# A change to a kernel

A Trainium2 kernel in Tile. Each change is traced through the code before it is run; then its result is given, and at the end why.

## The inputs

From the reference program:

~~~python
D_MODEL = 1024
BATCH = 1
SEQ = 256
DEPTH = 2
GRID_W = 64
N_EVEN = (DEPTH + 1) // 2
N_ODD = DEPTH // 2
D_FF = 4 * D_MODEL
NORM_EPS = 1e-6
SSD_HEAD_DIM = 64
SSD_WIDTH = D_MODEL
SSD_HEADS = SSD_WIDTH // SSD_HEAD_DIM
SSD_GROUPS = 2
SSD_STATE = 128
SSD_CONV = 5
SSD_CHUNK = 128
SSD_CONV_CH = SSD_WIDTH + 2 * SSD_GROUPS * SSD_STATE
NA_HEAD_DIM = 64
NA_WIDTH = D_MODEL
NA_HEADS = NA_WIDTH // NA_HEAD_DIM
NA_KH_MAX = 8
NA_KW = 16
AB_IN = SSD_WIDTH + SSD_CONV_CH + 2 * SSD_HEADS + 3 * NA_WIDTH
AB_MIX = SSD_WIDTH + NA_WIDTH
ML_HEADS = 8
ML_DV = 2 * D_MODEL // ML_HEADS
ML_DK = ML_DV // 2
ML_CHUNK = 128
ML_WIDTH = ML_HEADS * ML_DV
ML_QK = ML_HEADS * ML_DK
ML_IN = 2 * ML_QK + 2 * ML_WIDTH + 4 * ML_HEADS
kernel_name = "hybrid_ssd_natten_mlstm_encoder"
_first_inputs = setup_inputs
_narrow_inputs = setup_inputs
~~~

The reference program's inputs, by name, type and shape:

~~~text
x: float32 [1, 256, 1024]
c: float32 [1, 1024]
ada_w: float32 [2, 1024, 6144]
ada_b: float32 [2, 6144]
norm_g: float32 [2, 4, 1024]
mlp_w1: float32 [2, 1024, 4096]
mlp_w2: float32 [2, 4096, 1024]
ab_w_in: float32 [1, 1024, 5664]
ab_conv_w: float32 [1, 5, 1536]
ab_conv_b: float32 [1, 1536]
ab_dt_bias: float32 [1, 2, 16]
ab_a_log: float32 [1, 2, 16]
ab_d_skip: float32 [1, 16]
ab_ssd_norm: float32 [1, 1024]
ab_rpb: float32 [1, 16, 15, 31]
ab_w_out: float32 [1, 2048, 1024]
ml_w_in: float32 [1, 1024, 6176]
ml_gate_b: float32 [1, 4, 8]
ml_head_norm: float32 [1, 2048]
ml_w_out: float32 [1, 2048, 1024]
~~~

## The kernel

This version passes the check below. Parts that the changes do not touch are left out, as marked.

~~~python
from collections import deque
from contextlib import ExitStack
import numpy as np
import concourse.bass as bass
import concourse.tile as tile
from concourse import mybir
from concourse._compat import with_exitstack
F32 = mybir.dt.float32
F32R = mybir.dt.float32r
BF16 = mybir.dt.bfloat16
AF = mybir.ActivationFunctionType
ALU = mybir.AluOpType
AX = mybir.AxisListType
PSUM = bass.MemoryType.PSUM
P = 128
D = 1024
KT = D // P
NT = 2
SEQ = 256
EPS = 1e-6
NEG = -1.0e30
RAW_BUFS = 3
SPLIT_AHEAD = 2
# ... lines 24 to 29 stand in the diff
        self.nc = tc.nc
        self.io = io
        pool = lambda name, bufs, **kw: ctx.enter_context(tc.tile_pool(name=name, bufs=bufs, **kw))
        self.const = pool("const", 1)
        self.rawp = pool("rawp", RAW_BUFS)
        self.whp = pool("whp", SPLIT_BUFS)
        self.wlp = pool("wlp", SPLIT_BUFS)
        self.big = pool("big", 1)
        self.tmp = pool("tmp", 2)
        self.acc = pool("acc", 4, space=PSUM)
        self.sd = pool("sd", 2, space=PSUM)
# ... lines 41 to 44 left out
        self.qb = deque()
# ... lines 46 to 52 left out
            return self.sd.tile([P, 512], F32, name="sd")
# ... lines 54 to 57 left out
    def step(q):
        while q:
            try:
                next(q[0])
                return
            except StopIteration:
                q.popleft()
    def adv(self, n):
        for _ in range(n):
            self.step(self.qa)
            self.step(self.qb)
    def drain(self):
        while self.qa or self.qb:
            self.adv(1)
    def drain_a(self):
        while self.qa:
            self.step(self.qa)
    def slab(self, ap, nh=2, hw=1024, bufs=None, ada=None):
        self.slabs.append((ap, nh, hw, bufs, ada))
        self.count += 1 if ada else nh
    def event(self, fn, keys=(), side=0):
        self.events.append((fn, tuple(keys), side, self.count))
    def w(self, ap, fn, side=1, nh=2, hw=1024):
        n = len(self.slabs)
        base = self.count
        self.slab(ap, nh, hw)
        total = self.count
        for h in range(nh):
            self.count = base + h + 1
            self.event(lambda part, h=h: fn(h, *part[0]), [(n, h)], side)
        self.count = total
# ... lines 89 to 95 left out
        self.slab(ap, ada=fn)
    def call(self, fn):
        self.event(lambda parts: fn())
    def run(self):
# ... lines 100 to 103 left out
        def load():
            while queue and len(raws) < RAW_BUFS:
# ... lines 106 to 111 left out
        def prep(n, h):
# ... lines 113 to 120 left out
            if bufs:
                if h == 0:
                    wide[n] = [self.big.tile([P, 2048], F32R, name=b) for b in bufs]
                wh, wl = (v[:, h * hw:(h + 1) * hw] for v in wide[n])
            else:
                wh = self.whp.tile([P, 1024], F32R, name="wh")[:, :hw]
                wl = self.wlp.tile([P, 1024], F32R, name="wl")[:, :hw]
            src = raw[:, h * hw:(h + 1) * hw]
            with self.tc.high_priority(PREP_LEAD):
                nc.scalar.copy(out=wh, in_=src)
                nc.vector.tensor_tensor(out=wl, in0=src, in1=wh.bitcast(F32), op=ALU.subtract)
# ... lines 132 to 136 left out
        for fn, keys, side, need in self.events:
            while done < len(order) and done < need + SPLIT_AHEAD:
# ... lines 139 to 143 left out
    def mm_ws(self, out, wh, wl, xh, xl, nk=KT):
# ... lines 145 to 159 left out
    def setup(self):
        nc, io, const = self.nc, self.io, self.const
        def vec(name, shape, src):
            t = const.tile(shape, F32, name=name)
            self.late.append((t, src))
# ... lines 165 to 167 left out
        self.x = const.tile([P, NT, D], F32, name="x")
        xv = io["x"].rearrange("(t p) d -> p t d", p=P)
        for t in range(NT):
            self.late.append((self.x[:, t, :], xv[:, t, :]))
# ... lines 172 to 181 left out
        th = const.tile([P, KT], F32, name="cth")
        nc.scalar.activation(out=th, in_=self.cT, func=AF.Tanh, scale=0.5)
        nc.vector.scalar_tensor_tensor(out=th, in0=th, scalar=1.0, in1=self.cT, op0=ALU.add, op1=ALU.mult)
        self.cond = const.tile([P, KT], F32, name="cond")
        nc.vector.tensor_scalar(out=self.cond, in0=th, scalar1=0.5, scalar2=None, op0=ALU.mult)
        ones = const.tile([P, P], F32, name="ones")
        nc.vector.memset(ones, 1.0)
        self.nhalf = const.tile([P, 2], F32, name="nhalf")
        nc.vector.memset(self.nhalf, -0.5)
        def mask(name, cm, pat, cmp):
            m = const.tile([P, P], F32, name=name)
            nc.gpsimd.affine_select(out=m, in_=ones, pattern=[[pat, P]], base=0, channel_multiplier=cm,
                                    compare_op=cmp, fill=0.0)
            return m
        self.ident = mask("ident", 1, -1, ALU.is_equal)
        self.m_le = mask("m_le", -1, 1, ALU.is_ge)
        self.m_ge = mask("m_ge", 1, -1, ALU.is_ge)
        self.m_gt = mask("m_gt", 1, -1, ALU.is_gt)
        self.m_lt = mask("m_lt", -1, 1, ALU.is_gt)
        self.ones = ones
        self.onesr = const.tile([P, P], F32R, name="onesr")
        nc.vector.tensor_copy(out=self.onesr, in_=ones)
        pick = const.tile([48, 16], F32, name="pick")
        nc.vector.memset(pick, 0.0)
        for r in (0, 32):
            nc.gpsimd.affine_select(out=pick[r:r + 16], in_=pick[r:r + 16], pattern=[[-1, 16]], base=0,
# ... lines 208 to 213 stand in the diff
    def load_late(self):
        for t, src in self.late:
            self.nc.sync.dma_start(out=t, in_=src)
        self.late = []
    def setup_late(self):
        nc = self.nc
        self.load_late()
        nc.vector.tensor_scalar(out=self.convw, in0=self.convw, scalar1=0.5, scalar2=None, op0=ALU.mult)
        nc.vector.tensor_scalar(out=self.convb, in0=self.convb, scalar1=0.5, scalar2=None, op0=ALU.mult)
        nc.scalar.activation(out=self.nea, in_=self.nea, func=AF.Exp)
        nc.vector.tensor_scalar(out=self.nea, in0=self.nea, scalar1=-1.0, scalar2=None, op0=ALU.mult)
    def row_parts(self, hi_lo, rows, src):
        nc = self.nc
        nc.vector.tensor_copy(out=hi_lo[0:rows], in_=src)
        nc.vector.tensor_tensor(out=hi_lo[32:32 + rows], in0=src, in1=hi_lo[0:rows].bitcast(F32), op=ALU.subtract)
    def add_ada(self, layer, j, where):
        st = {}
        def slab(s):
            def fn(raw):
                nc = self.nc
                if s == 0:
                    acc = st["acc"] = self.tmp.tile([P, D], F32, name="ada", bufs=1)
                    nc.gpsimd.memset(acc, 0.0)
                    nc.scalar.dma_start(out=acc[0:1, :], in_=self.io["ada_b"][layer, j])
                    if j % 3:
                        st["g"] = self.tmp.tile([P, D], F32, name="bc", bufs=1)
# ... lines 240 to 242 left out
                for q in range(2):
                    col = self.cond[:, 2 * s + q:2 * s + q + 1]
                    nc.vector.scalar_tensor_tensor(out=acc, in0=raw[:, q * D:(q + 1) * D], scalar=col, in1=acc,
                                                   op0=ALU.mult, op1=ALU.add)
# ... lines 247 to 249 left out
        for s in range(4):
            where.append((self.io["ada_w"][layer, j, s], slab(s)))
    def ada_end(self, layer, j, acc, g):
        nc = self.nc
        out = self.tmp.tile([P, D], F32, name=("shift", "scale", "gate")[j % 3], bufs=1)
        for q in range(2):
# ... lines 256 to 258 left out
            nc.scalar.copy(out=hi, in_=acc[:, sl])
            nc.vector.tensor_tensor(out=lo, in0=acc[:, sl], in1=hi.bitcast(F32), op=ALU.subtract)
# ... lines 261 to 263 left out
            if j % 3 == 0:
                nc.scalar.copy(out=out[:, sl], in_=ps)
            elif j % 3 == 1:
                nc.vector.scalar_tensor_tensor(out=out[:, sl], in0=ps, scalar=1.0, in1=g[:, sl],
                                               op0=ALU.add, op1=ALU.mult)
# ... lines 269 to 275 left out
        def a(n=1):
            for _ in range(n):
                if q:
                    self.ada(*q.popleft())
        return a
    def squares(self, views):
        nc = self.nc
        ss = self.tmp.tile([P, 2], F32, name="ss", bufs=4)
        for i, v in enumerate(views):
            junk = self.tmp.tile([P, 512], BF16, name="junk", bufs=1)
            nc.scalar.activation(out=junk, in_=v, func=AF.Square, scale=1.0 / 32.0, accum_out=ss[:, i:i + 1])
        return ss
    def rstd_of(self, ss):
        nc = self.nc
        r = self.tmp.tile([P, 1], F32, name="rstd", bufs=4)
        nc.vector.tensor_scalar(out=r, in0=ss[:, 0:1], scalar1=ss[:, 1:2], scalar2=EPS, op0=ALU.add, op1=ALU.add)
        nc.gpsimd.tensor_tensor(out=r, in0=r, in1=self.nhalf[:, 0:1], op=ALU.pow)
        return r
    def sub_end(self, t, banks, out=None):
# ... lines 295 to 297 left out
        ss = self.squares(banks)
# ... lines 299 to 301 left out
        r = self.rstd_of(ss)
        for q in range(2):
            nc.vector.scalar_tensor_tensor(out=x[q], in0=m[q], scalar=r, in1=x[q], op0=ALU.mult, op1=ALU.add)
# ... lines 305 to 308 left out
        ss = self.squares(x)
        for q in range(2):
            nc.vector.tensor_tensor(out=m[q], in0=x[q], in1=self.mod[1][:, hs[q]], op=ALU.mult)
        r = self.rstd_of(ss)
        if t == 0:
            self.hh = self.big.tile([P, KT, SEQ], F32R, name="hh")
            self.hl = self.big.tile([P, KT, SEQ], F32R, name="hl")
        for q in range(2):
            nc.vector.scalar_tensor_tensor(out=m[q], in0=m[q], scalar=r, in1=self.mod[0][:, hs[q]],
                                           op0=ALU.mult, op1=ALU.add)
            ps = self.bank()
            for k in range(4):
                nc.tensor.transpose(out=ps[:, k * P:(k + 1) * P], in_=m[q][:, k * P:(k + 1) * P],
                                    identity=self.ident)
            dst = (slice(None), slice(4 * q, 4 * q + 4), slice(t * P, (t + 1) * P))
            self.split_t(ps.rearrange("p (k t) -> p k t", k=4), self.hh[dst], self.hl[dst])
    def split_t(self, src, hi, lo, scale=None):
        nc = self.nc
        if scale is None:
# ... lines 328 to 348 left out
    def start(self):
        nc, io = self.nc, self.io
        def begin():
# ... lines 352 to 354 left out
            self.xn = self.big.tile([P, NT, D], F32, name="xt")
            for t in range(NT):
                xt = self.x[:, t, :]
# ... lines 358 to 362 left out
            zf = self.tmp.tile([P, 512], F32, name="s2", bufs=3)
# ... lines 364 to 369 left out
        def block(kt):
            def fn(raw):
# ... lines 372 to 374 left out
                for k in range(1, KT - START_PE):
                    nc.vector.scalar_tensor_tensor(out=acc, in0=raw[:, k * 256:(k + 1) * 256],
                                                   scalar=self.cond[:, k:k + 1], in1=acc, op0=ALU.mult, op1=ALU.add)
# ... lines 378 to 384 left out
                for t in range(NT):
                    nc.tensor.transpose(out=ps[:, (t + 2) * P:(t + 3) * P], in_=self.xn[:, t, kt * P:(kt + 1) * P],
                                        identity=self.ident)
                col = self.tmp.tile([P, 2], F32, name="adcol")
                nc.vector.tensor_tensor(out=col, in0=ps[:, 0:2], in1=self.ab_f[:, :, kt], op=ALU.add)
                nc.vector.scalar_tensor_tensor(out=col[:, 1:2], in0=col[:, 1:2], scalar=1.0,
                                               in1=self.ng_f[:, kt:kt + 1], op0=ALU.add, op1=ALU.mult)
                hf = self.tmp.tile([P, SEQ], F32, name="s2", bufs=3)
                nc.vector.tensor_scalar(out=hf, in0=ps[:, 256:512], scalar1=col[:, 1:2], scalar2=col[:, 0:1],
                                        op0=ALU.mult, op1=ALU.add)
                self.split_t(hf, self.hh[:, kt, :], self.hl[:, kt, :])
            return fn
        def prod(kt):
            def fn(h, wh, wl):
# ... lines 399 to 407 left out
                if kt == KT - 1:
                    for m in range(6):
                        ct = 6 * h + m
                        xc = self.xc[h][:, m, :]
                        nc.scalar.copy(out=xc[:, 2:258],
                                       in_=self.cbk[ct // 2][:, (ct % 2) * 256:(ct % 2 + 1) * 256])
                        self.qa.append(self.conv_side(ct, xc))
            return fn
        begin()
        for kt in range(KT):
            self.ada(io["ada_first"][kt], block(kt))
            if kt == 2:
                self.call(self.setup_late)
            self.w(io["w_xbc"][kt], prod(kt), 0, 2, 768)
        def mid():
            self.only_sd = False
            self.xt = self.big.tile([P, NT, D], F32, name="xt")
            self.bT = self.big.tile([P, 2, SEQ], F32, name="bT")
            self.cTT = self.big.tile([P, 2, SEQ], F32, name="cTT")
            self.bt = self.big.tile([P, NT, 2, P], F32, name="bt")
        self.call(mid)
    def small_unit(self, name, side):
        nc = self.nc
        def fn(h, wh, wl):
            ps = self.abank()
            self.mm_ws(ps[:, :256], wh, wl, self.hh, self.hl)
            v = self.tmp.tile([32, SEQ], F32, name="s2", bufs=3)
            nc.scalar.copy(out=v, in_=ps[0:32, :256])
            ps = self.bank()
            for t in range(NT):
                nc.tensor.transpose(out=ps[:, t * 32:(t + 1) * 32], in_=v[:, t * P:(t + 1) * P],
                                    identity=self.ident[0:32, 0:32])
# ... lines 440 to 443 left out
    def conv_side(self, ct, xc):
        nc = self.nc
        if ct < 8:
            a = self.tmp.tile([P, SEQ], F32, name="cva")
        elif ct < 10:
            a = self.bT[:, ct - 8, :]
        else:
            a = self.cTT[:, ct - 10, :]
        nc.scalar.activation(out=a, in_=xc[:, 0:SEQ], func=AF.Identity, scale=self.convw[:, ct, 0:1],
                             bias=self.convb[:, ct:ct + 1])
        for j in range(1, 5):
            nc.vector.scalar_tensor_tensor(out=a, in0=xc[:, j:j + SEQ], scalar=self.convw[:, ct, j:j + 1], in1=a,
                                           op0=ALU.mult, op1=ALU.add)
        th = self.tmp.tile([P, SEQ], F32, name="s2", bufs=3)
        nc.scalar.activation(out=th, in_=a, func=AF.Tanh)
        nc.vector.scalar_tensor_tensor(out=a, in0=th, scalar=1.0, in1=a, op0=ALU.add, op1=ALU.mult)
        if ct < 10:
            ps = self.bank()
            for t in range(NT):
                nc.tensor.transpose(out=ps[:, t * P:(t + 1) * P], in_=a[:, t * P:(t + 1) * P], identity=self.ident)
            dst = self.xt[:, :, ct * P:(ct + 1) * P] if ct < 8 else self.bt[:, :, ct - 8, :]
            nc.scalar.copy(out=dst, in_=ps[:, :SEQ].rearrange("p (t c) -> p t c", t=NT))
        yield
    def dt_side(self, ps):
        nc = self.nc
        v = self.tmp.tile([P, NT, 32], F32, name="dtv", bufs=1)
        nc.vector.tensor_tensor(out=v, in0=ps, in1=self.dtb.unsqueeze(1).broadcast_to([P, NT, 32]), op=ALU.add)
# ... lines 471 to 473 left out
        nc.scalar.activation(out=e, in_=e, func=AF.Exp, scale=-1.0)
        l = self.log1p(e, [P, NT, 32])
        self.dt = self.big.tile([P, NT, 32], F32, name="dt")
        nc.vector.scalar_tensor_tensor(out=self.dt, in0=v, scalar=0.0, in1=l, op0=ALU.max, op1=ALU.add)
        adt = self.tmp.tile([P, NT, 32], F32, name="dtv", bufs=1)
        nc.vector.tensor_tensor(out=adt, in0=self.dt, in1=self.nea.unsqueeze(1).broadcast_to([P, NT, 32]),
                                op=ALU.mult)
        yield
        ps = self.bank()
        jobs = [(self.m_le, 0, 0), (self.m_le, 1, 0), (self.m_ge, 0, 1), (self.m_ge, 1, 1),
                (self.m_gt, 0, 0), (self.m_lt, 1, 1)]
# ... lines 485 to 492 stand in the diff
        for d in range(2):
            nc.vector.tensor_tensor(out=dec[:, 4 + d, :], in0=dec[:, 4 + d, :],
                                    in1=self.dt[:, d, d * 16:(d + 1) * 16], op=ALU.mult)
        self.wst = (dec[:, 4, :], dec[:, 5, :])
        yield
        ps = self.bank()
        for i in range(4):
            nc.tensor.transpose(out=ps[0:16, i * P:(i + 1) * P], in_=cs[:, i, :], identity=self.ident)
        zf = self.tmp.tile([48, 512], F32, name="s2", bufs=3)
        nc.vector.memset(zf, 0.0)
        self.csr = self.big.tile([48, 512], F32R, name="csr")
        nc.vector.tensor_copy(out=self.csr, in_=zf)
        self.row_parts(self.csr, 16, ps[0:16, :])
        yield
    def ssd_side(self):
        nc = self.nc
        b64 = lambda v: v.unsqueeze(2).broadcast_to([P, 8, 64])
        v3 = lambda v: v.rearrange("p (h d) -> p h d", d=64)
        self.y = self.big.tile([P, NT, D], F32, name="y")
        ps = self.bank()
        for c in range(NT):
            for g in range(2):
                i = 2 * g + c
                nc.tensor.matmul(out=ps[:, i * P:(i + 1) * P], lhsT=self.bT[:, g, c * P:(c + 1) * P],
                                 rhs=self.cTT[:, g, c * P:(c + 1) * P], start=True, stop=True)
        cb = self.big.tile([P, 4, P], F32, name="cb")
        nc.scalar.copy(out=cb, in_=ps)
        yield
        for g in range(2):
            gs = slice(g * 512, (g + 1) * 512)
            hs = slice(g * 8, (g + 1) * 8)
            for d in range(2):
                src, dst = d, 1 - d
                xw = self.tmp.tile([P, 512], F32, name="s2", bufs=3)
                nc.vector.tensor_tensor(out=v3(xw), in0=v3(self.xt[:, src, gs]), in1=b64(self.wst[d][:, hs]),
                                        op=ALU.mult)
                ps = self.bank()
                nc.tensor.matmul(out=ps, lhsT=self.bt[:, src, g, :], rhs=xw, start=True, stop=True)
                st = self.tmp.tile([P, 512], F32, name="s2", bufs=3)
                nc.scalar.copy(out=st, in_=ps)
                ps = self.bank()
                nc.tensor.matmul(out=ps, lhsT=self.cTT[:, g, dst * P:(dst + 1) * P], rhs=st, start=True, stop=True)
                yv = self.y[:, dst, gs]
                nc.vector.tensor_tensor(out=v3(yv), in0=v3(ps), in1=b64(self.cum[d][:, hs]), op=ALU.mult)
                t = self.tmp.tile([P, 512], F32, name="s2", bufs=3)
                nc.vector.tensor_tensor(out=v3(t), in0=v3(self.xt[:, dst, gs]), in1=b64(self.dsk[:, hs]),
                                        op=ALU.mult)
                nc.vector.tensor_tensor(out=yv, in0=yv, in1=t, op=ALU.add)
                yield
        for hp in range(8):
            g = hp // 4
            e = self.tmp.tile([P, 2, 2, 2, P], F32, name="w4")
            for d in range(2):
# ... lines 546 to 565 stand in the diff
                for c in range(NT):
                    h = 2 * hp + i
                    nc.scalar.activation(out=e[:, 1, i, c, :], in_=e[:, 1, i, c, :], func=AF.Copy,
                                         scale=self.dt[:, c, 16 + h:17 + h])
                    nc.vector.scalar_tensor_tensor(out=m[:, i, c, :], in0=e[:, 0, i, c, :],
                                                   scalar=self.dt[:, c, h:h + 1], in1=e[:, 1, i, c, :],
                                                   op0=ALU.mult, op1=ALU.add)
            nc.vector.tensor_tensor(out=m, in0=m, in1=cb[:, 2 * g:2 * g + 2, :].unsqueeze(1).broadcast_to([P, 2, 2, P]),
# ... lines 574 to 576 left out
            for c in range(NT):
                for i in range(2):
                    h = 2 * hp + i
                    nc.tensor.matmul(out=ps[:, c * P + i * 64:c * P + (i + 1) * 64], lhsT=m[:, i, c, :],
                                     rhs=self.xt[:, c, h * 64:(h + 1) * 64], start=True, stop=True)
            yv = self.y[:, :, hp * P:(hp + 1) * P]
            nc.vector.tensor_tensor(out=yv, in0=ps[:, :256].rearrange("p (c d) -> p c d", c=2), in1=yv, op=ALU.add)
            yield
    def na_qk_unit(self, j, which):
        nc = self.nc
        def fn(h, wh, wl):
            if h == 0:
                self.qkps = self.abank()
                if which == 0:
                    self.qk = self.tmp.tile([P, 2, 2, SEQ], F32, name="qk")
            ps = self.qkps[:, h * 256:(h + 1) * 256]
            self.mm_ws(ps, wh, wl, self.hh, self.hl)
            if which == 0:
                nc.scalar.activation(out=self.qk[:, 0, h, :].rearrange("p (f r w) -> p f r w", f=2, r=4),
                                     in_=ps.rearrange("p (r f w) -> p f r w", r=4, f=2), func=AF.Copy, scale=0.125)
            else:
                nc.scalar.copy(out=self.qk[:, 1, h, :], in_=ps)
                self.qb.append(self.na_side(2 * j + h, self.qk[:, :, h, :]))
        return fn
    def na_side(self, pair, qk):
        nc = self.nc
        pts = []
        for i in range(2):
# ... lines 605 to 607 left out
            for f in range(2):
                nc.tensor.matmul(out=ps[:, f * 160:(f + 1) * 160], lhsT=qk[rows, 0, f * P:(f + 1) * P],
                                 rhs=qk[rows, 1, :].rearrange("p (r w) -> p r w", w=64)[:, :, f * 24:f * 24 + 40],
                                 start=True, stop=True)
            bias = self.tmp.tile([P, 320], F32, name="rpb")
            nc.sync.dma_start(out=bias, in_=self.io["rpb"][head])
            s = self.tmp.tile([P, 320], F32, name="nas")
            mx = self.tmp.tile([P, 2], F32, name="namx")
            for f in range(2):
                fs = slice(f * 160, (f + 1) * 160)
                nc.vector.tensor_tensor_reduce(out=s[:, fs], in0=ps[:, fs], in1=bias[:, fs], op0=ALU.add,
                                               op1=ALU.max, scale=1.0, scalar=-3.0e38, accum_out=mx[:, f:f + 1])
# ... lines 620 to 624 left out
            for f in range(2):
                nc.scalar.activation(out=win[f], in_=s[:, f * 160:(f + 1) * 160].rearrange("p (r w) -> p r w", w=40),
                                     func=AF.Exp, bias=mx[:, f:f + 1], accum_out=nsum[:, f:f + 1])
            nc.vector.reciprocal(out=nsum, in_=nsum)
            for f in range(2):
                nc.scalar.activation(out=win[f], in_=win[f], func=AF.Copy, scale=nsum[:, f:f + 1])
            yield
            ps = self.bank()
            for kk in range(NT):
                for f in range(2):
                    nc.tensor.transpose(out=ps[:, (kk * 2 + f) * P:(kk * 2 + f + 1) * P],
                                        in_=pad[:, f, kk * P:(kk + 1) * P], identity=self.ident)
            pt = self.tmp.tile([P, 512], F32, name="nap")
            nc.scalar.copy(out=pt, in_=ps)
            pts.append(pt)
            yield
        ps = self.bank()
# ... lines 642 to 646 left out
        nc.scalar.copy(out=self.nay[:, pair, :].rearrange("p (r f w) -> p f r w", r=4, f=2),
# ... lines 648 to 654 left out
    def rows_unit(self, half, evac):
        def fn(h, wh, wl):
            if half == 0 and h == 0:
                self.rps = [self.abank() for _ in range(NT)]
            for t in range(NT):
                self.rows_mm(self.rps[t], t, 2 * half + h, wh, wl)
            if half == 1 and h == 1:
                for t in range(NT):
                    evac(t, self.rps[t])
        return fn
    def rows_head(self, aps, bufs, evac, late):
        def fn(parts):
            pss = []
            for t in range(NT):
                ps = self.abank()
                for i, (wh, wl) in enumerate(parts):
                    self.rows_mm(ps, t, i, wh, wl)
                pss.append(ps)
                if not late:
                    evac(t, ps)
            if late:
                for t in range(NT):
                    evac(t, pss[t])
        self.group(aps, [bufs, None], fn)
# ... lines 679 to 689 left out
    def kslab_tail(self, aps, bufs, s, get, out=None):
# ... lines 691 to 696 left out
    def pair_t(self, rows, scale=None):
        nc = self.nc
        ps = self.bank()
        for k in range(2):
            for t in range(NT):
                nc.tensor.transpose(out=ps[:, (k * 2 + t) * P:(k * 2 + t + 1) * P], in_=rows(k, t),
                                    identity=self.ident)
        hi = self.tmp.tile([P, 2, SEQ], F32R, name="uh", bufs=3)
        lo = self.tmp.tile([P, 2, SEQ], F32R, name="ul", bufs=3)
        if scale is None:
            self.split_t(ps.rearrange("p (k t) -> p k t", k=2), hi, lo)
        else:
            for k in range(2):
                self.split_t(ps[:, k * 256:(k + 1) * 256], hi[:, k, :], lo[:, k, :], scale=scale(k))
        return hi, lo
    def pair_f(self, src):
        hi = self.tmp.tile([P, 2, SEQ], F32R, name="uh", bufs=3)
# ... lines 714 to 720 stand in the diff
            if s < n and s not in pairs:
                pairs[s] = make(s)
        def get(k):
            s = k // 2
            prep(s)
            if k % 2 == 0:
                prep(s + 1)
# ... lines 728 to 733 stand in the diff
        self.call(ready)
        self.kslab_tail(ws[n - 2:], tail_bufs, n - 2, get)
    def layer0(self):
        nc, io = self.nc, self.io
        a = self.spread([(0, 2), (0, 3), (0, 4)])
        self.start()
        self.small_unit("w_dt", self.dt_side)
# ... lines 741 to 746 stand in the diff
        self.call(begin)
        for g in range(2):
            for half in range(2):
# ... lines 750 to 756 stand in the diff
            self.step(self.qa)
            self.nay = self.big.tile([P, KT, SEQ], F32, name="nay")
        self.call(conv_done)
# ... lines 760 to 766 stand in the diff
                r = self.rstd_of(zss[t])
                nc.vector.scalar_tensor_tensor(out=self.y[:, t, :], in0=self.y[:, t, :], scalar=r, in1=self.snorm,
# ... lines 769 to 777 stand in the diff
            for half in range(2):
                def evac(t, ps, g=g):
                    sl = slice(g * 512, (g + 1) * 512)
                    th = self.tmp.tile([P, 512], F32, name="s2", bufs=3)
                    nc.scalar.activation(out=th, in_=ps, func=AF.Tanh, scale=0.5)
                    nc.vector.scalar_tensor_tensor(out=th, in0=th, scalar=1.0, in1=ps, op0=ALU.add, op1=ALU.mult)
                    yv = self.y[:, t, sl]
                    nc.vector.scalar_tensor_tensor(out=yv, in0=yv, scalar=0.5, in1=th, op0=ALU.mult, op1=ALU.mult)
                    if g == 0:
                        zss[t] = self.tmp.tile([P, 2], F32, name="zss")
                    junk = self.tmp.tile([P, 512], BF16, name="junk", bufs=1)
# ... lines 789 to 801 stand in the diff
        def head_evac(t, ps):
            m = self.tmp.tile([P, 512], F32, name="rm")
            nc.scalar.activation(out=m, in_=ps, func=AF.Relu)
            nc.vector.tensor_tensor(out=m, in0=m, in1=m, op=ALU.mult)
            ps = self.bank()
            for k in range(4):
                nc.tensor.transpose(out=ps[:, k * P:(k + 1) * P], in_=m[:, k * P:(k + 1) * P], identity=self.ident)
            for j in range(2):
                if t == 0:
                    us[j] = tuple(self.tmp.tile([P, 2, SEQ], F32R, name=n, bufs=3) for n in ("uh", "ul"))
# ... lines 812 to 814 left out
        self.rows_head([io["mlp_w1h"][layer, i] for i in range(2)], head_bufs, head_evac, False)
        a = self.spread(ada_js)
        def w1(j):
            def fn(h, wh, wl):
# ... lines 819 to 821 left out
                if h == 1:
                    m = self.tmp.tile([P, 512], F32, name="rm")
                    nc.scalar.activation(out=m, in_=self.ups, func=AF.Relu)
                    uh = self.tmp.tile([P, 2, SEQ], F32R, name="uh", bufs=3)
                    ul = self.tmp.tile([P, 2, SEQ], F32R, name="ul", bufs=3)
# ... lines 827 to 829 left out
                    nc.vector.tensor_tensor(out=ul, in0=mv, in1=uh.bitcast(F32), op=ALU.subtract)
# ... lines 831 to 836 left out
        for j in range(2, 16):
            self.w(io["mlp_w1"][layer, j - 2], w1(j))
            w2(j - 2)
            while done < n_ada and done * 14 <= (j - 1) * n_ada:
                a()
                done += 1
        self.kslab_tail([io["mlp_w2"][layer, j] for j in (14, 15)], ("xt", "y"), 14, get, out)
    def gates_side(self, ps):
        nc = self.nc
        gt = self.big.tile([P, NT, 32], F32, name="gt")
        nc.vector.tensor_tensor(out=gt, in0=ps, in1=self.gtb.unsqueeze(1).broadcast_to([P, NT, 32]), op=ALU.add)
# ... lines 848 to 853 left out
        nc.scalar.activation(out=e, in_=e, func=AF.Exp, scale=-1.0)
# ... lines 855 to 857 left out
        nc.vector.tensor_tensor(out=lf, in0=lf, in1=l, op=ALU.subtract)
        yield
        ps = self.bank()
# ... lines 861 to 866 left out
        mm(out=o(1, 0), lhsT=self.m_ge, rhs=lf[:, 0, 1, :], start=True, stop=False)
        mm(out=o(1, 0), lhsT=self.ones, rhs=lf[:, 1, 1, :], start=False, stop=True)
        gb = self.tmp.tile([P, 2, NT, 8], F32, name="dtc", bufs=1)
        nc.vector.tensor_copy(out=gb, in_=ps[:, :32].rearrange("p (d t h) -> p d t h", d=2, t=2))
        ga = self.big.tile([P, 2, NT, 8], F32, name="dt")
        self.nga = self.big.tile([P, 2, NT, 8], F32, name="cs")
        for t in range(NT):
            nc.vector.tensor_tensor(out=ga[:, :, t, :], in0=gv[:, t, :, 0, :], in1=gb[:, :, t, :], op=ALU.subtract)
        nc.vector.tensor_scalar(out=self.nga, in0=ga, scalar1=-1.0, scalar2=None, op0=ALU.mult)
        yield
        ps = self.bank()
        ar = self.big.tile([8, 2, SEQ], F32, name="bT")
        for d in range(2):
            for t in range(NT):
                c0 = (d * 2 + t) * P
                nc.tensor.transpose(out=ps[0:8, c0:c0 + P], in_=ga[:, d, t, :], identity=self.ident)
        nc.vector.tensor_copy(out=ar, in_=ps[0:8, :].rearrange("p (d t) -> p d t", d=2))
        m = self.big.tile([8, 2, SEQ], F32, name="cTT")
        zf = self.tmp.tile([48, 512], F32, name="s2", bufs=3)
        nc.vector.memset(zf, 0.0)
        self.mrow = self.big.tile([48, 512], F32R, name="csr")
        nc.vector.tensor_copy(out=self.mrow, in_=zf)
        for d in range(2):
            src, dst = ar[:, d, :], m[:, d, :]
            if d == 1:
                src, dst = src[:, ::-1], dst[:, ::-1]
            nc.vector.tensor_tensor_scan(out=dst, data0=src, data1=src, initial=0.0, op0=ALU.max, op1=ALU.max)
        self.row_parts(self.mrow, 8, m.rearrange("p d t -> p (d t)"))
        yield
        self.thr = self.big.tile([P, 2, NT, 8], F32, name="dec")
        ps = self.bank()
        for d in range(2):
            for t in range(NT):
                i = 2 * d + t
                nc.tensor.transpose(out=ps[:, i * 8:(i + 1) * 8], in_=m[:, d, t * P:(t + 1) * P],
                                    identity=self.ident[0:8, 0:8])
        nc.vector.tensor_tensor(out=self.thr, in0=ps[:, :32].rearrange("p (d t h) -> p d t h", d=2, t=2), in1=gb,
                                op=ALU.add)
        nc.scalar.activation(out=self.thr, in_=self.thr, func=AF.Exp, scale=-1.0)
        yield
    SPAN = {(0, 0): (0, 0, 256), (0, 1): (256, 128, 128), (1, 0): (0, 0, 128), (1, 1): (128, 0, 256)}
    def ml_scores(self, h):
# ... lines 909 to 914 left out
        for d in range(2):
            nc.tensor.matmul(out=mps[:, d * 256:(d + 1) * 256], lhsT=self.pick[:, h:h + 1].broadcast_to([48, P]),
                             rhs=self.mrow[:, d * 256:(d + 1) * 256], start=True, stop=True)
        e = self.tmp.tile([P, 2, 384], F32, name="w4")
        for (d, s), (c0, t0, n) in self.SPAN.items():
            nc.scalar.activation(out=e[:, d, c0:c0 + n], in_=mps[:, d * 256 + t0:d * 256 + t0 + n], func=AF.Relu,
                                 bias=self.nga[:, d, s, h:h + 1])
        nc.scalar.activation(out=e, in_=e, func=AF.Exp, scale=-1.0)
        for d in range(2):
            blk = e[:, d].rearrange("p (b t) -> p b t", t=P)[:, 0:3:2, :]
            cm = -1 if d == 0 else 1
            nc.gpsimd.affine_select(out=blk, in_=blk, pattern=[[0, 2], [-cm, P]], base=0, channel_multiplier=cm,
                                    compare_op=ALU.is_ge, fill=0.0)
# ... lines 928 to 936 left out
    def ml_head(self, h, eh, el):
        nc = self.nc
        hv = h % 2
        vh, vl = self.vparts[h // 2]
        vl = vl[hv]
        hd = self.big.tile([P, NT, SEQ], F32, name=f"np{h % 2}")
        ss = self.tmp.tile([P, NT], F32, name="mlss")
        for t in range(NT):
            num = [self.bank() for _ in range(2)]
            for d in range(2):
                keys = [s for s in range(NT) if (s <= t if d == 0 else s >= t)]
                jobs = []
                for s in keys:
                    c0, t0, _ = self.SPAN[d, s]
                    cs = slice(c0 + t * P - t0, c0 + (t + 1) * P - t0)
                    jobs += [(eh[d][:, cs], vh[:, s, hv, :]), (eh[d][:, cs], vl[:, s, :]),
                             (el[d][:, cs], vh[:, s, hv, :])]
# ... lines 954 to 963 left out
            nc.scalar.activation(out=hd[:, t, :], in_=num[0][:, 0:256], func=AF.Copy, scale=den[:, 0:1])
            nc.vector.scalar_tensor_tensor(out=hd[:, t, :], in0=num[1][:, 0:256], scalar=den[:, 1:2],
                                           in1=hd[:, t, :], op0=ALU.mult, op1=ALU.add)
            junk = self.tmp.tile([P, 512], BF16, name="junk", bufs=1)
            nc.scalar.activation(out=junk[:, :256], in_=hd[:, t, :], func=AF.Square, scale=1.0 / 16.0,
                                 accum_out=ss[:, t:t + 1])
            yield
# ... lines 971 to 979 stand in the diff
        for h in range(2):
            s[h] = self.ml_scores(h)
            yield
        for h in range(8):
            while h // 2 not in self.vparts:
                yield
            yield from self.ml_head(h, *s.pop(h))
            if h + 2 < 8:
                s[h + 2] = self.ml_scores(h + 2)
# ... lines 989 to 1009 stand in the diff
        self.call(begin)
        for which in range(2):
            for j in range(4):
                def fn(h, wh, wl, which=which, j=j):
                    if h == 0:
                        self.qkps = self.abank()
                    ps = self.qkps[:, h * 256:(h + 1) * 256]
                    self.mm_ws(ps, wh, wl, self.hh, self.hl)
# ... lines 1018 to 1048 stand in the diff
                       lambda s: self.pair_t(lambda k, t: self.so[t][:, (2 * s + k) * P:(2 * s + k + 1) * P],
                                             lambda k: self.hng[:, 2 * s + k:2 * s + k + 1]), ("xt", "y"))
    def build(self):
        self.setup()
        self.layer0()
        self.mlp(0, [(0, 5), (1, 0), (1, 1)], ("nay", "y"))
        self.layer1(("v", "nay"))
        self.mlp(1, [(1, 5)], ("v", "nay"), self.io["out"])
# ... lines 1057 to 1076 left out
def _rpb(rpb):
# ... lines 1078 to 1081 left out
    for f in range(2):
# ... lines 1083 to 1089 left out
        out[:, :, f] = np.where(inside[None, :, None, :], g, np.float32(NEG))
# ... lines 1091 to 1093 left out
def layout(x, c, ada_w, ada_b, norm_g, mlp_w1, mlp_w2, ab_w_in, ab_conv_w, ab_conv_b, ab_dt_bias, ab_a_log,
           ab_d_skip, ab_ssd_norm, ab_rpb, ab_w_out, ml_w_in, ml_gate_b, ml_head_norm, ml_w_out):
    w0, w1 = ab_w_in[0], ml_w_in[0]
    ac = np.ascontiguousarray
    return {
# ... lines 1099 to 1119 left out
        "ab_w_out": _ks(ab_w_out[0]),
# ... lines 1121 to 1125 left out
        "ml_w_v": _rows(w1[:, 2048:4096]),
        "ml_w_o": _rows(w1[:, 4096:6144]),
# ... lines 1128 to 1132 left out
def kernel(**inputs):
# ... lines 1134 to 1138 left out
    for name, a in arrays.items():
        feeds[f"in_{name}"] = a
        aps[name] = nc.dram_tensor(f"in_{name}", a.shape, mybir.dt.from_np(a.dtype), kind="ExternalInput").ap()
    aps["out"] = nc.dram_tensor("out_0", (SEQ, D), F32, kind="ExternalOutput").ap()
# ... lines 1143 to 1145 left out
    return r.results[0]["out_0"].reshape(1, SEQ, D)
~~~

## The check

Each version is built for the chip and then run in the instruction-level simulator with its race detector on. The run must end, and the outputs must be finite and agree with the reference within bounds. A version can fail by a data race, a semaphore race, a deadlock, NaN or inf, wrong values, a read of memory that it has not written, or a refusal by the build. The simulator fills memory that was never written with NaN and refuses most reads of bytes that still belong to an earlier tile. Tile gives a tile its slot at its first write; tiles of one tag take their slots in the order in which the code first writes them, while other ready work may be reordered; a deadlock over slots is found when the kernel is built.

## Change 1, to the kernel above

~~~diff
--- before.py
+++ after.py
@@ -24,6 +24,7 @@
 SPLIT_BUFS = 3
 PREP_LEAD = 50
 START_PE = 2
+ML_RATE = 2
 class Trunk:
     def __init__(self, ctx, tc, io):
         self.tc = tc
@@ -208,6 +209,8 @@
                                     channel_multiplier=1, compare_op=ALU.not_equal, fill=1.0)
         self.pick = const.tile([48, 16], F32R, name="pickr")
         nc.vector.tensor_copy(out=self.pick, in_=pick)
+        self.identr = const.tile([P, P], F32R, name="identr")
+        nc.vector.tensor_copy(out=self.identr, in_=self.ident)
         self.onezero = const.tile([P, 2], F32, name="onezero")
         nc.vector.memset(self.onezero[:, 0:1], 1.0)
         nc.vector.memset(self.onezero[:, 1:2], 0.0)
@@ -485,8 +488,10 @@
         for i, (m, c, d) in enumerate(jobs):
             nc.tensor.matmul(out=ps[:, i * 16:(i + 1) * 16], lhsT=m, rhs=adt[:, c, d * 16:(d + 1) * 16],
                              start=True, stop=True)
-        cs = self.cs = self.big.tile([P, 4, 16], F32, name="cs")
+        cs = self.tmp.tile([P, 4, 16], F32, name="dtc", bufs=1)
         nc.vector.tensor_copy(out=cs, in_=ps[:, :64])
+        self.ncs = self.big.tile([P, 4, 16], F32, name="cs")
+        nc.vector.tensor_scalar(out=self.ncs, in0=ps[:, :64], scalar1=-1.0, scalar2=None, op0=ALU.mult)
         dec = self.big.tile([P, 6, 16], F32, name="dec")
         nc.scalar.activation(out=dec, in_=ps[:, :96], func=AF.Exp)
         self.cum = (dec[:, 1, :], dec[:, 2, :])
@@ -546,20 +551,16 @@
                 ps = self.bank()
                 for i in range(2):
                     h = 2 * hp + i
-                    nc.tensor.matmul(out=ps[:, i * 256:(i + 1) * 256],
-                                     lhsT=self.pick[:, h:h + 1].broadcast_to([48, P]),
-                                     rhs=self.csr[:, d * 256:(d + 1) * 256], start=True, stop=True)
+                    pv = ps[:, i * 256:(i + 1) * 256]
+                    nc.tensor.matmul(out=pv, lhsT=self.pick[:, h:h + 1].broadcast_to([48, P]),
+                                     rhs=self.csr[:, d * 256:(d + 1) * 256], start=True, stop=False)
+                    nc.tensor.matmul(out=pv, lhsT=self.identr, rhs=self.far[d], start=False, stop=True)
                 for i in range(2):
                     for c in range(NT):
                         h = 2 * hp + i
                         nc.scalar.activation(out=e[:, d, i, c, :],
-                                             in_=ps[:, i * 256 + c * P:i * 256 + (c + 1) * P], func=AF.Relu,
-                                             scale=-1.0, bias=self.cs[:, 2 * d + c, h:h + 1])
-                cm = -1 if d == 0 else 1
-                ev = e[:, d].rearrange("p i c t -> p (i c) t")
-                nc.scalar.activation(out=ev, in_=ev, func=AF.Exp, scale=-1.0)
-                nc.gpsimd.affine_select(out=ev, in_=ev, pattern=[[0, 4], [-cm, P]], base=0, channel_multiplier=cm,
-                                        compare_op=ALU.is_ge, fill=0.0)
+                                             in_=ps[:, i * 256 + c * P:i * 256 + (c + 1) * P], func=AF.Exp,
+                                             bias=self.ncs[:, 2 * d + c, h:h + 1])
                 yield
             m = self.tmp.tile([P, 2, 2, P], F32, name="rm")
             for i in range(2):
@@ -714,7 +715,7 @@
         lo = self.tmp.tile([P, 2, SEQ], F32R, name="ul", bufs=3)
         self.split_t(src, hi, lo)
         return hi, lo
-    def mixer_out(self, ws, make, tail_bufs):
+    def mixer_out(self, ws, make, tail_bufs, a=None):
         pairs = {}
         n = len(ws)
         def prep(s):
@@ -728,6 +729,8 @@
             return tuple(v[:, k % 2, :] for v in pairs[s])
         for s in range(n - 2):
             self.w(ws[s], self.kslab_unit(s, get), 3)
+            if a:
+                a(2 if s < n - 3 else 12)
         def ready():
             prep(n - 2)
             prep(n - 1)
@@ -741,6 +744,12 @@
         def begin():
             self.v = self.big.tile([P, NT, D], F32, name="v")
             self.qa.append(self.ssd_side())
+            self.far = []
+            for d, m in ((0, self.m_gt), (1, self.m_lt)):
+                f = self.big.tile([P, 2, P], F32R, name=f"far{d}")
+                nc.vector.tensor_scalar(out=f, in0=m.unsqueeze(1).broadcast_to([P, 2, P]), scalar1=NEG, scalar2=None,
+                                        op0=ALU.mult)
+                self.far.append(f)
             self.npad = [self.big.tile([P, 2, SEQ], F32, name=f"np{i}") for i in range(2)]
             for v in self.npad:
                 nc.gpsimd.memset(v, 0.0)
@@ -750,7 +759,7 @@
                 def evac(t, ps, g=g):
                     nc.scalar.copy(out=self.v[:, t, g * 512:(g + 1) * 512], in_=ps)
                 self.w(io["w_v"][g, half], self.rows_unit(half, evac), 2)
-                a()
+            a()
         def conv_done():
             while self.qa and self.qa[0].__name__ != "ssd_side":
                 self.step(self.qa)
@@ -760,7 +769,7 @@
         for j in range(4):
             self.w(io["w_q"][j], self.na_qk_unit(j, 0), 3)
             self.w(io["w_k"][j], self.na_qk_unit(j, 1), 3)
-            a(2)
+            a()
         zss = {}
         def zside():
             for t in range(NT):
@@ -769,9 +778,8 @@
                                                op0=ALU.mult, op1=ALU.mult)
                 yield
         def load_snorm():
-            self.snorm = self.tmp.tile([P, D], F32, name="bc", bufs=1)
+            self.snorm = self.big.tile([P, D], F32, name="v")
             nc.scalar.dma_start(out=self.snorm, in_=io["ssd_norm"].partition_broadcast(P))
-        a(12)
         self.call(load_snorm)
         self.call(self.drain_a)
         for g in range(2):
@@ -789,13 +797,14 @@
                     nc.scalar.activation(out=junk, in_=yv, func=AF.Square, scale=1.0 / 32.0,
                                          accum_out=zss[t][:, g:g + 1])
                 self.w(io["w_z"][g, half], self.rows_unit(half, evac), 3)
+            a()
         self.call(self.drain)
         self.call(lambda: self.qa.append(zside()))
         def make(s):
             if s < 4:
                 return self.pair_f(self.nay[:, 2 * s:2 * s + 2, :])
             return self.pair_t(lambda k, t: self.y[:, t, (2 * s - 8 + k) * P:(2 * s - 7 + k) * P])
-        self.mixer_out([io["ab_w_out"][(s + 4) % 8] for s in range(8)], make, ("xt", "v"))
+        self.mixer_out([io["ab_w_out"][(s + 4) % 8] for s in range(8)], make, ("xt", "v"), a)
     def mlp(self, layer, ada_js, head_bufs, out=None):
         nc, io = self.nc, self.io
         us = {}
@@ -971,9 +980,9 @@
         nc.vector.tensor_scalar(out=ss, in0=ss, scalar1=EPS, scalar2=None, op0=ALU.add)
         nc.gpsimd.tensor_tensor(out=ss, in0=ss, in1=self.nhalf, op=ALU.pow)
         for t in range(NT):
-            sv = self.so[t][:, h * 256:(h + 1) * 256]
-            nc.vector.scalar_tensor_tensor(out=sv, in0=hd[:, t, :], scalar=ss[:, t:t + 1], in1=sv,
-                                           op0=ALU.mult, op1=ALU.mult)
+            nc.vector.tensor_scalar(out=self.so[t][:, h * 256:(h + 1) * 256], in0=hd[:, t, :],
+                                    scalar1=ss[:, t:t + 1], scalar2=0.5, op0=ALU.mult, op1=ALU.mult)
+        self.heads_done = h + 1
         yield
     def ml_side(self):
         s = {}
@@ -989,21 +998,38 @@
                 yield
     def layer1(self, head_bufs):
         nc, io = self.nc, self.io
+        self.vparts = {}
+        self.heads_done = 0
+        def v_evac(g):
+            def evac(t, ps):
+                if t == 0:
+                    self.vh = self.tmp.tile([P, NT, 2, 258], F32R, name="qk")
+                    tags = (("bT", "cTT"), ("bt", "cb"))[g % 2]
+                    self.vl = [self.big.tile([P, NT, 258], F32R, name=n) for n in tags]
+                vh, vl = self.vh, self.vl
+                nc.scalar.copy(out=vh[:, t, :, 0:256], in_=ps.rearrange("p (h d) -> p h d", h=2))
+                nc.vector.tensor_copy(out=vh[:, t, :, 256:258],
+                                      in_=self.onezero.unsqueeze(1).broadcast_to([P, 2, 2]))
+                for hv in range(2):
+                    nc.vector.tensor_tensor(out=vl[hv][:, t, 0:256], in0=ps[:, hv * 256:(hv + 1) * 256],
+                                            in1=vh[:, t, hv, 0:256].bitcast(F32), op=ALU.subtract)
+                    nc.vector.tensor_scalar(out=vl[hv][:, t, 256:258], in0=self.onezero, scalar1=0.0,
+                                            scalar2=None, op0=ALU.mult)
+                if t == 1:
+                    self.vparts[g] = (vh, vl)
+            return evac
         def o_evac(g):
             def evac(t, ps):
-                if g == 0 and t == 0:
-                    self.so = [self.big.tile([P, 2 * D], F32, name=n) for n in ("v", "nay")]
+                while self.heads_done < 2 * g + 2:
+                    self.step(self.qb)
+                th = self.tmp.tile([P, 512], F32, name="s2", bufs=3)
+                nc.scalar.activation(out=th, in_=ps, func=AF.Tanh, scale=0.5)
                 dst = self.so[t][:, g * 512:(g + 1) * 512]
-                nc.scalar.activation(out=dst, in_=ps, func=AF.Tanh, scale=0.5)
-                nc.vector.tensor_scalar(out=dst, in0=dst, scalar1=0.5, scalar2=0.5, op0=ALU.mult, op1=ALU.add)
+                nc.vector.scalar_tensor_tensor(out=dst, in0=th, scalar=1.0, in1=dst, op0=ALU.add, op1=ALU.mult)
             return evac
-        self.rows_head([io["ml_w_o"][0, i] for i in range(2)], head_bufs, o_evac(0), True)
+        self.rows_head([io["ml_w_v"][0, i] for i in range(2)], head_bufs, v_evac(0), True)
         a = self.spread([(1, 2), (1, 3), (1, 4)])
         self.small_unit("w_gates", self.gates_side)
-        for g in range(1, 4):
-            for half in range(2):
-                self.w(io["ml_w_o"][g, half], self.rows_unit(half, o_evac(g)), 1)
-            a(2)
         def begin():
             self.qT = self.big.tile([P, KT, SEQ], F32, name="xt")
             self.kT = self.big.tile([P, KT, SEQ], F32, name="y")
@@ -1018,31 +1044,17 @@
                     dst = (self.qT, self.kT)[which][:, 2 * j + h, :]
                     nc.scalar.activation(out=dst, in_=ps, func=AF.Copy, scale=128.0 ** -0.5 if which == 0 else 1.0)
                 self.w(io["ml_w_q" if which == 0 else "ml_w_k"][j], fn, 1)
-                a()
+                if j % 2:
+                    a()
         def chain():
             self.drain()
-            self.vparts = {}
+            self.so = [self.big.tile([P, 2 * D], F32, name=n) for n in ("v", "nay")]
             self.qb.append(self.ml_side())
         self.call(chain)
-        for g in range(4):
+        for kind, g in (("v", 1), ("o", 0), ("v", 2), ("o", 1), ("v", 3), ("o", 2), ("o", 3)):
+            evac = v_evac(g) if kind == "v" else o_evac(g)
             for half in range(2):
-                def evac(t, ps, g=g):
-                    if t == 0:
-                        self.vh = self.tmp.tile([P, NT, 2, 258], F32R, name="qk")
-                        tags = (("bT", "cTT"), ("bt", "cb"))[g % 2]
-                        self.vl = [self.big.tile([P, NT, 258], F32R, name=n) for n in tags]
-                    vh, vl = self.vh, self.vl
-                    nc.scalar.copy(out=vh[:, t, :, 0:256], in_=ps.rearrange("p (h d) -> p h d", h=2))
-                    nc.vector.tensor_copy(out=vh[:, t, :, 256:258],
-                                          in_=self.onezero.unsqueeze(1).broadcast_to([P, 2, 2]))
-                    for hv in range(2):
-                        nc.vector.tensor_tensor(out=vl[hv][:, t, 0:256], in0=ps[:, hv * 256:(hv + 1) * 256],
-                                                in1=vh[:, t, hv, 0:256].bitcast(F32), op=ALU.subtract)
-                        nc.vector.tensor_scalar(out=vl[hv][:, t, 256:258], in0=self.onezero, scalar1=0.0,
-                                                scalar2=None, op0=ALU.mult)
-                    if t == 1:
-                        self.vparts[g] = (vh, vl)
-                self.w(io["ml_w_v"][g, half], self.rows_unit(half, evac), 3)
+                self.w(io["ml_w_" + kind][g, half], self.rows_unit(half, evac), ML_RATE)
             a()
         a(12)
         self.mixer_out([io["ml_w_out"][s] for s in range(8)],
~~~

### Trace

1. The hunks in order.
 - `ML_RATE = 2`: side rate for the layer-1 v/o units.
 - Setup: const `identr` [128,128] F32R, 512 B per partition.
 - `dt_side`: `cs` moves to `tmp` tag `dtc`; `self.ncs` takes `big` tag `cs`; both come from `ps[:, :64]`.
 - `ssd_side`: a second matmul adds `far[d]`; one Exp with bias `ncs`; Relu and `affine_select` go.
 - `mixer_out`: optional `a`, called per slab.
 - `layer0.begin`: `far0`, `far1`, [128,2,128] F32R, 1024 B each.
 - `layer0`: fewer `a()` calls; `snorm` moves from `tmp` `bc` to `big` `v`.
 - `ml_head`: `so` is now written, not multiplied in place; `heads_done` is set.
 - `layer1`: `v_evac(0)` replaces `o_evac(0)` at the head; `v_evac` uses `qk` and `bT`/`cTT` or `bt`/`cb`; `o_evac` waits on `heads_done` in Python.
 - `chain`: allocates `so` on `v`, `nay`. The v and o units interleave.

2. `identr` is written by `nc.vector.tensor_copy(out=self.identr, in_=self.ident)` in `setup`, before any event, and read in `ssd_side`. It is a VectorE write into SBUF with an F32R output, as `onesr` is. The writer precedes the reader.

3. `cs` on `dtc`. It is read by the four transposes after a yield. The next printed `dtc` tile is `gb` in `gates_side`, which runs in layer 1. `log1p` is left out, but its call stands before `cs`. `ncs` is a VectorE write from one PSUM input with SBUF output, 4-byte. In layer 1 `self.nga` takes tag `cs` after layer 0 has drained.

4. Is the mask the right way round? For d=0 the old select kept `-p + t >= 0`. The new penalty sits where `m_gt` is 1, which is `p - t > 0`, the exact complement. For d=1 it kept `p - t >= 0`, and `m_lt` is `t - p > 0`. `identr.T @ far` is `far`, with columns c*128+t, matching `ps[:, i * 256 + c * P ...]`. The exponent is row(t) - cs(s) on kept places, which is at most about zero, since the sums only fall. Elsewhere it is about -1e30, finite, and Exp gives 0. Old value: exp(-relu(cs - row)), the same on kept places. Correct.

5. The accumulation. For i=0: start=True on columns 0:256, then start=False on the same columns, then i=1 with start=True. The Trainium skill's PSUM page says such a start clears the written bits of the whole 2 KiB bank in the written quadrants, not the data. Group i=0 is finished by then, so nothing is lost. Both matmuls write all 128 partitions. The rhs of shape [128,2,128] holds 256 elements for a 256-column output.

6. `far` is assigned in `begin` after `self.qa.append(self.ssd_side())`. Does the generator read it too soon? Appending a generator executes none of its body, and `begin` completes before any `step`. Written first.

7. `snorm` on `v`. `load_snorm` is traced while `na_side` generators in `qb` may still read `self.v`. The DMA then waits for the old `v` to be released. The consumers of `snorm` are only in `zside`, appended after `self.call(self.drain)`, so no reader of the old `v` depends on `snorm`; the blocked DMA can be ordered behind them. The tail weight on `v` comes later, after `zside`'s two steps. No cycle is visible.

8. Ada count in layer 0: three j times four slabs is 12. Calls: 2 (w_v) + 4 (q/k) + 2 (z) = 8; `mixer_out` adds 2 at s=0 and 2 at s=1, making 12, and has more at later s. All are queued before the tail. `bc` no longer holds `snorm`, so `g` is free to use it. Lines of `ada_end` that pick its bank are left out; it already runs beside held accumulators in `mlp`.

9. `ml_head` and `o_evac`: old product hd * ss * (0.5 tanh + 0.5). New: hd * ss * 0.5, then (th + 1) * that. Equal. For `o` g=0 the loop needs heads 0 and 1, which need `vparts[0]`; g=3 needs `vparts[3]`, set before. In Python the loop ends.

10. Now the lifetimes of `v_evac(0)`. It is the evac of the first layer-1 event, `rows_head(..., v_evac(0), True)`. At t=0, `tags = (("bT", "cTT"), ("bt", "cb"))[g % 2]` with g=0 gives `bT`, `cTT`, so `self.vl = [bT tile, cTT tile]` of [128,2,258] F32R. Both are written there, and both are kept in `self.vparts[0]`. Their last readers are in `ml_head`: `vl = vl[hv]`, head 0 reading the `bT` tile and head 1 the `cTT` tile.

11. Who else uses these tags? The `big` pool has one buffer: `self.big = pool("big", 1)`. `gates_side` is not altered, and it has `ar = self.big.tile([8, 2, SEQ], F32, name="bT")` and `m = self.big.tile([8, 2, SEQ], F32, name="cTT")`. It is queued by `self.small_unit("w_gates", self.gates_side)`, an event after the `rows_head` event. So on tag `bT` the first writes come in the order vl[0] of g=0, then `ar`; on `cTT`, vl[1] of g=0, then `m`.

12. Does anything free vl[0] before `ar` is needed? Its release needs all its accessors, so it needs head 0's matmuls with `(eh[d][:, cs], vl[:, s, :])`. Those need `eh`, made from `e` in `ml_scores(0)`, which reads `self.mrow` (the pick matmul) and `self.nga`. `mrow` is filled by `self.row_parts(self.mrow, 8, m...)`; `m` is the scan of `ar`; and `ar` cannot be written until vl[0] gives up `bT`. The chain closes: `ar` -> release of vl[0] -> head 0 -> scores 0 -> `mrow` -> `m` -> `ar`. The same loop exists through `cTT`: `m` waits for head 1, whose scores need `m`.

13. Could reordering break it? Every link is a data dependence or the single slot, and writes of one tag keep the code's order. No priority changes that. In the old code the v evacuations were traced after `chain` had run `self.drain()`, so `ar` and `m` had finished; moving group 0 ahead of the gates removed that.

14. Other layer-1 places. `qk` has two buffers, and vh of g=2 follows heads 0 and 1. `so` on `v`/`nay` follows the head weights, whose readers are the head matmuls. Space grows by about 2.5 KiB plus a small `dtc` growth; the total cannot be formed from the printed lines.

15. Weighing: the mask rewrite, the `snorm` move and the gate algebra hold. The slot cycle on `bT`/`cTT` is certain on every schedule and would be met while the build schedules layer 1. A space refusal is only possible, without evidence. The forecast is a deadlock over slots.

Verdict before the run: it deadlocks (chance of passing: 3 in 100).

### Result

The version deadlocked.

~~~text
DeadlockException: Deadlock detected!
Tile bc_6475 (needed by I-6476, InstDMACopy from kernel.py::244) is waiting for a slot of tag 'bc' (without tag= or offset=, a tile's tag is its name) of pool 'tmp' (bufs=1); all of that tag's slots are held by bc_5110.
Tile bT_5092 (needed by I-5097, InstTensorCopy from kernel.py::892) is waiting for a slot of tag 'bT' (without tag= or offset=, a tile's tag is its name) of pool 'big' (bufs=1); all of that tag's slots are held by bT_4940.
Tile sd_5626 (needed by I-5627, InstMatmult from kernel.py::921) is waiting for a slot of tag 'sd' (without tag= or offset=, a tile's tag is its name) of pool 'sd' (bufs=2); all of that tag's slots are held by sd_5091, sd_5600.
Tile qk_6170 (needed by I-6174, InstTensorCopy from kernel.py::1011) is waiting for a slot of tag 'qk' (without tag= or offset=, a tile's tag is its name) of pool 'tmp' (bufs=2); all of that tag's slots are held by qk_4939, qk_5779.
Tile bt_6510 (needed by I-6515, InstTensorScalarPtr from kernel.py::1016) is waiting for a slot of tag 'bt' (without tag= or offset=, a tile's tag is its name) of pool 'big' (bufs=1); all of that tag's slots are held by bt_5780.
Tile cb_6511 (needed by I-6517, InstTensorScalarPtr from kernel.py::1016) is waiting for a slot of tag 'cb' (without tag= or offset=, a tile's tag is its name) of pool 'big' (bufs=1); all of that tag's slots are held by cb_5781.
Tile ada_7413 (needed by I-7414, InstMemset from kernel.py::239) is waiting for a slot of tag 'ada' (without tag= or offset=, a tile's tag is its name) of pool 'tmp' (bufs=1); all of that tag's slots are held by ada_6472.
Tile wh_6454 (needed by I-6456, InstTensorCopy from kernel.py::131) is waiting for a slot of tag 'wh' (without tag= or offset=, a tile's tag is its name) of pool 'whp' (bufs=3); all of that tag's slots are held by wh_6408, wh_6430, wh_6436.
[cut]
~~~

## Trying a fix

Steps 10 to 12 found this fault. The message's `bT_5092`, wanted by I-5097, is `ar`; its holder `bT_4940` is group 0's first `vl`, beside `qk_4939`. The `sd`, `qk`, `bt` and `cb` lines appear to queue behind that cycle. The message is cut.

~~~diff
--- before.py
+++ after.py
@@ -1005,5 +1005,5 @@
                 if t == 0:
                     self.vh = self.tmp.tile([P, NT, 2, 258], F32R, name="qk")
-                    tags = (("bT", "cTT"), ("bt", "cb"))[g % 2]
+                    tags = (("bt", "cb"), ("bT", "cTT"))[g % 2]
                     self.vl = [self.big.tile([P, NT, 258], F32R, name=n) for n in tags]
                 vh, vl = self.vh, self.vl
~~~

Group 0 now holds `bt` and `cb`, which no printed line of `gates_side` or `ml_scores` takes, so `ar` and `m` get `bT` and `cTT`. Group 1 takes those after `chain` has drained the gates; groups 2 and 3 follow heads already traced. Each tag's largest tile stays 2064 bytes, so space does not grow. Left-out lines using `bt` or `cb`, and a hidden fault in the banks, `snorm` or the new ada places, remain the risks. Chance of passing: 80 in 100.

The patched version passed the check.

The run confirms that swapping the tag pairs cures the fault for the check; the patched version was not run on a chip. Nothing of the change is undone. What differs is the sharing: group 1's low parts, not group 0's, now share `bT` and `cTT` with `ar` and `m` and wait for their readers. The pass also ends the doubt about left-out lines using `bt` or `cb`. The printed lines show no other place to mend.

## Why change 1 failed

The rule comes from `big` being `pool("big", 1)`: the tiles of one tag take its slot in the order of their first writes, so an earlier tile must not need a later one's result before its release. Before the change this could not arise, since every v evacuation was traced after `chain` ran `self.drain()`, when the gates had already had both tags.

On a chip. The build stops while the instructions are being ordered, so no program exists and nothing reaches a chip.

The trace in hindsight. The forecast was right, and steps 10 to 12 decided it. The `cTT` half of step 12 is not in the printed message, since `m` needs `ar` first and the text is cut.

Recounted: 8 ada calls before `mixer_out` plus 2 and 2 make 12; `identr` at 512 B and `far` at 2048 B make 2.5 KiB. Step 7 leaned on left-out lines of `na_side`. The patched version keeps `self.call(load_snorm)` where the change left it and passes, so that step holds. The pass also closes step 14's doubt about space.

To carry over. When a change moves a producer ahead of a stage it used to follow, list the single-buffer tags it takes and check whether that later stage first writes the same tag while the producer's last reader depends on that stage's result.
